# A change to a kernel

A Trainium2 kernel in Tile. Each change is traced through the code before it is run; then its result is given, and at the end why.

## The inputs

From the reference program:

~~~python
D_MODEL = 1024
BATCH = 1
SEQ = 128
DEPTH = 2
DEC_BATCH = 1
DEC_SEQ = 512
PAST_LEN = 256
GRID_W = 64
D_FF = 2816
N_MOD = 9
NORM_EPS = 1e-6
CHUNK = 128
D_SSM = 256
SSM_HEADS = 4
SSM_HEAD_DIM = 64
SSM_STATE = 128
SSM_GROUPS = 2
SSM_CONV = 3
SSM_CONV_CH = D_SSM + 2 * SSM_GROUPS * SSM_STATE
SSM_IN = D_SSM + SSM_CONV_CH + 2 * SSM_HEADS
D_HY = 256
HY_ORDER = 2
HY_CONV = 3
HY_BANDS = 16
HY_EMB = 1 + 2 * HY_BANDS
HY_HIDDEN = 64
HY_FAST_DECAY = 0.3
HY_SLOW_DECAY = 1.5
HY_TARGET = 1e-2
HY_IN = (HY_ORDER + 1) * D_HY
HY_FILT = 2 * HY_ORDER * D_HY
D_RET = 256
RET_HEADS = 4
RET_HEAD_DIM = 64
RET_IN = 4 * D_RET
ATT_HEADS = 4
ATT_KV_HEADS = 2
HEAD_DIM = 64
D_ATT = ATT_HEADS * HEAD_DIM
ATT_IN = D_ATT + 2 * ATT_KV_HEADS * HEAD_DIM
WINDOW = 128
ATT_BLOCK = 128
ROPE_BASE = 10000.0
D_MIX = D_SSM + D_HY + D_RET + D_ATT
D_IN = SSM_IN + HY_IN + RET_IN + ATT_IN
kernel_name = 'hybrid_ssd_hyena_retention_swa_prefix_trunk'
~~~

The reference program's inputs, by name, type and shape:

~~~text
x_prompt: float32 [1, 128, 1024]
x_sample: float32 [1, 512, 1024]
cache_k: float32 [1, 2, 256, 2, 64]
cache_v: float32 [1, 2, 256, 2, 64]
state_ssd: float32 [1, 2, 2, 4, 128, 64]
state_ret: float32 [1, 2, 2, 4, 64, 64]
c: float32 [1, 1024]
c_ctx: float32 [1024]
w_mod: float32 [2, 1024, 9216]
b_mod: float32 [2, 9216]
norm_w: float32 [2, 3, 1024]
ffn_w_in: float32 [2, 2, 1024, 5632]
ffn_w_out: float32 [2, 2, 2816, 1024]
mix_w_in: float32 [2, 1024, 3336]
mix_w_out: float32 [2, 1024, 1024]
ssd_conv_w: float32 [2, 3, 768]
ssd_conv_b: float32 [2, 768]
ssd_dt_bias: float32 [2, 2, 4]
ssd_a_log: float32 [2, 2, 4]
ssd_d: float32 [2, 4]
ssd_norm_w: float32 [2, 256]
hy_conv_w: float32 [2, 3, 768]
hy_conv_b: float32 [2, 768]
hy_w1: float32 [2, 33, 64]
hy_b1: float32 [2, 64]
hy_w2: float32 [2, 64, 64]
hy_b2: float32 [2, 64]
hy_w3: float32 [2, 64, 1024]
hy_freq: float32 [2, 64]
hy_bias: float32 [2, 2, 256]
ret_decay_logit: float32 [2, 2, 4]
ret_gn_w: float32 [2, 256]
attn_q_norm: float32 [2, 64]
attn_k_norm: float32 [2, 64]
attn_sink: float32 [2, 4]
~~~

## The kernel

This version passes the check below. Parts that the changes do not touch are left out, as marked.

~~~python
import math
from contextlib import ExitStack, contextmanager
import numpy as np
import concourse.bass as bass
import concourse.tile as tile
from concourse import mybir
from concourse.masks import make_identity
F32 = mybir.dt.float32
F32R = mybir.dt.float32r
AF = mybir.ActivationFunctionType
ALU = mybir.AluOpType
AX = mybir.AxisListType
PSUM = bass.MemoryType.PSUM
ADD, SUB, MUL, MAX, MIN, POW = ALU.add, ALU.subtract, ALU.mult, ALU.max, ALU.min, ALU.pow
NL = 2
EPS = 1e-6
NEG = -1.0e30
# ... lines 18 to 36 left out
class Trunk:
    def __init__(self, ctx, tc, I, O, tap=None):
        self.ctx, self.tc, self.nc, self.I, self.O = ctx, tc, tc.nc, I, O
        self.tap = tap or (lambda name, ap: None)
# ... lines 41 to 60 left out
    def mm(self, out, lhsT, rhs, start=True, stop=True, **k):
# ... lines 62 to 80 left out
    def small(self, shape, tag, bufs=2, dt=F32):
        return self.sp.tile(shape, dt, tag=tag, name=tag, bufs=bufs)
    def rsqrt(self, out, in_, scale):
# ... lines 84 to 86 left out
        self.ts(v[:n, :w], in_, scale, MUL, EPS, ADD)
        self.nc.gpsimd.tensor_tensor(out, v[:n, :w], self.mhalf[:n, :w], op=POW)
    def setup(self):
        tc, nc, ctx, I = self.tc, self.nc, self.ctx, self.I
        pool = lambda name, bufs=1, **k: ctx.enter_context(tc.tile_pool(name=name, bufs=bufs, **k))
        self.cp = cp = pool("const")
        self.sp = pool("small", 2)
        self.wp = pool("w", 3)
        self.ringp = pool("ring", NB)
        self.mmp = pool("mmp", 3, space=PSUM)
        self.mxp = pool("mxp", 5, space=PSUM)
        self.ssum, self.V = {}, {}
# ... lines 99 to 109 left out
        self.cs = self.ring("cs")[:, :256].rearrange("p (a b) -> p a b", a=8)
# ... lines 111 to 113 left out
        for li in range(NL):
            t = cp.tile([128, PC.n], F32, name=f"par{li}")
            self.dma(t, I["par"][li])
            self.par.append(t)
        self.xnew()
        self.hw = [[cp.tile([128, 8, 322 if g == 0 else 320], F32R, name=f"h{p}{g}") for g in range(2)] for p in "hl"]
        self.hh, self.hl = ([[self.hw[p][g][:, m, 0:320] for g in range(2)] for m in range(8)] for p in range(2))
# ... lines 121 to 123 left out
    def ring(self, name, n=640, dt=F32):
        return self.ringp.tile([128, n], dt, tag="ring", name=name)
    def xnew(self):
        t = [self.ring(f"x{m}") for m in range(8)]
        self.x = [[t[m][:, 320 * g : 320 * g + 320] for g in range(2)] for m in range(8)]
    def xload(self, src, behind=False):
        for g in range(2):
            for m in range(8):
                i = self.nc.sync.dma_start(out=self.x[m][g], in_=src[m, :, g * 320 : (g + 1) * 320])
                if behind:
                    self.tc.keep_in_program_order(i)
    def xspill(self, li, g):
        if g == 0:
            self.xd = self.drp.tile([8, 128, 640], F32, name=f"xd{li}")
        for m in range(8):
            self.dma(self.xd[m, :, g * 320 : (g + 1) * 320], self.x[m][g])
    def setup_mix(self, cp):
        I = self.I
# ... lines 142 to 152 left out
    def tmp(self):
        with self.tc.tile_pool(name="tmp", bufs=2, side="right", reuse_waits="tile") as self.tp:
            yield
    def modulation_start(self, li, idx, pool, blocks=range(4)):
        pm = self.par[li]
        for cb in blocks:
            cb += 4 * idx
            ps = self.mx(256)
            for kh in range(2):
                raw = pool.tile([128, 1024], F32, tag="wms", name="wms", bufs=WMS)
                self.dma(raw, self.I["wmod"][cb, kh])
                for kt in range(4):
                    self.mm(ps[32 * kt : 32 * kt + 32, :], self.cs[:, kh * 4 + kt, :],
                            raw[:, kt * 256 : (kt + 1) * 256], start=kh == 0, stop=kh == 1)
            row = pool.tile([128, 256], F32, tag="modrow", name="modrow", bufs=2)
            self.acopy(row, ps)
            p2 = self.mx(2, 2)
            for i in range(2):
                self.mm(p2[:, i, :], row[:, i * 128 : (i + 1) * 128], self.sel)
            b = pm[:, PC.b_mod][:, 2 * cb : 2 * cb + 2]
            self.tt(self.mod[li][:, 2 * cb : 2 * cb + 2, :], p2, b.unsqueeze(2).to_broadcast([128, 2, 2]), ADD)
            self.mod_finish(li, idx, 2 * cb - 8 * idx, 2)
    def mod_finish(self, li, idx, first, count):
        pm = self.par[li]
        m = self.mod[li][:, 8 * idx + first : 8 * idx + first + count, :]
        n, what = divmod(idx, 3)
# ... lines 179 to 183 left out
    def condb_start(self, pool):
        cb = pool.tile([128, 2, 1024], F32, name="condb", bufs=1)
        for j in range(4):
            row = self.ring("condrow")[:1, :512]
            self.dma(row, self.I["condr"][j : j + 1])
            ps = self.mx(512)
            self.mm(ps, self.ones[0:1, :], row)
            self.act(cb[:, j // 2, 512 * (j % 2) : 512 * (j % 2) + 512], ps, AF.Silu)
        return cb
    def modulation(self, todo, pool, tiles=range(8), bufs=2, pin=False, cb=None):
        nc = self.nc
        if cb is None:
            cb = pool.tile([128, 2, 1024], F32, name="condb", bufs=1)
            self.dma(cb, self.I["condb"])
            self.act(cb, cb, AF.Silu)
        for li, idx in todo:
            for mt in tiles:
                mt += 8 * idx
                raw = pool.tile([128, 1024], F32, tag="wm", name="wm", bufs=bufs)
                self.dma(raw, self.I["wmodT"][li, mt])
                for st in range(2):
                    junk = pool.tile([128, 1024], mybir.dt.bfloat16, tag="wmj", name="wmj", bufs=1)
                    i = self.modpiece(junk, raw, cb[:, st], self.mod[li][:, mt, st : st + 1])
                    if pin:
                        self.tc.keep_in_program_order(i)
                        if st == 0:
                            yield
                self.tt(self.mod[li][:, mt], self.mod[li][:, mt],
                        self.par[li][:, PC.b_mod][:, mt : mt + 1].to_broadcast([128, 2]), ADD)
                if idx % 3 == 1:
                    self.mod_finish(li, idx, mt - 8 * idx, 1)
                elif mt == 8 * idx + 7:
                    self.mod_finish(li, idx, 0, 8)
                yield
    def modpiece(self, junk, raw, cb, out):
        return self.nc.vector.tensor_tensor_reduce(junk, raw, cb, 1.0, 0.0, op0=MUL, op1=ADD, accum_out=out)
    def square(self, m, g, adder=None):
        if m == 0 and g not in self.ssum:
            self.ssum[g] = self.tp.tile([128, 320], F32, tag="nsum", name="nsum", bufs=2), set()
        s, seen = self.ssum[g]
        if m in seen:
            return
        seen.add(m)
        if m == 0:
            self.act(s, self.x[m][g], AF.Square)
        else:
            sq = self.tp.tile([128, 320], F32, tag="nt", name="nsq", bufs=2)
            self.act(sq, self.x[m][g], AF.Square)
            (adder or (self.nc.vector if g and m > 5 else self.nc.gpsimd)).tensor_tensor(s, s, sq, op=ADD)
    def norm_stats(self, g, adder, pin):
        for m in range(8):
            self.square(m, g, adder)
        s = self.ssum.pop(g)[0]
        ps = self.mx(8)
        for j in range(5):
            i = self.mm(ps[:64, j : j + 1], s[:, 64 * j : 64 * j + 64], self.ones[:, 0:1])
            if pin:
                self.tc.keep_in_program_order(i)
        rs = self.small([64, 5], "nrs")
        self.rsqrt(rs, ps[:64, 0:5], 1.0 / 1024)
        yield
        dg = self.tp.tile([128, 320], F32, tag="nt", name="ndg", bufs=2)[:64].rearrange("p (a b) -> p a b", a=5)
        self.tt(dg, self.ident[:64, :64].unsqueeze(1).to_broadcast([64, 5, 64]),
                rs.unsqueeze(2).to_broadcast([64, 5, 64]), MUL)
        pb = self.mx(320)
        self.mm(pb, self.ones[:64, :], dg.rearrange("p a b -> p (a b)"))
        return pb
    def shifts(self, li, n):
        sh = self.mod[li][:, 24 * n : 24 * n + 8, :]
        self.acopy(self.hw[0][0][:, :, 320:322], sh)
        self.tt(self.hw[1][0][:, :, 320:322], sh, self.hw[0][0][:, :, 320:322].bitcast(F32), SUB)
    def norm(self, li, n, g, adder=None, pin=False):
        pb = yield from self.norm_stats(g, adder or self.nc.gpsimd, pin)
        yield
        for m in range(0, 8, 2):
            t = self.ring("nx").rearrange("p (a b) -> p a b", a=2)
            for i in range(2):
                for a, b, st in GCOLS[g]:
                    self.stt(t[:, i, a:b], self.x[m + i][g][:, a:b], self.sc[li][:, n, m + i, st : st + 1], pb[:, a:b], MUL, MUL)
            hi = self.hw[0][g][:, m : m + 2, 0:320]
            self.acopy(hi, t)
            self.tt(self.hw[1][g][:, m : m + 2, 0:320], t, hi.bitcast(F32), SUB)
    def norm7(self, li, n, g):
        pb = yield from self.norm_stats(g, self.nc.gpsimd, False)
        yield
        self.V[g] = []
        for m in range(0, 8, 2):
            t = self.ring("nv").rearrange("p (a b) -> p a b", a=2)
            for i in range(2):
                for a, b, st in GCOLS[g]:
                    self.stt(t[:, i, a:b], self.x[m + i][g][:, a:b], self.sc[li][:, n, m + i, st : st + 1], pb[:, a:b], MUL, MUL)
                    self.act(t[:, i, a:b], t[:, i, a:b], AF.Identity, bias=self.mod[li][:, 24 * n + m + i, st : st + 1])
            self.split(self.hw[0][g][:, m : m + 2, 0:320], self.hw[1][g][:, m : m + 2, 0:320], t)
            self.V[g].append(t)
    def sums(self, j):
        b11, b21, b12, b22 = (self.V[g][j + 2 * i] for g in range(2) for i in range(2))
        T = lambda p, i: self.T[p][:, 2 * j : 2 * j + 2, i]
        self.tt(b11, b12, b11, SUB)
        self.tt(b12, b12, b22, SUB)
        self.split(T(0, 0), T(1, 0), b12)
        self.tt(b22, b22, b11, SUB)
        self.split(T(0, 1), T(1, 1), b22)
        self.tt(b21, b21, b22, SUB)
        self.split(T(0, 2), T(1, 2), b21)
    def split(self, hi, lo, t):
        self.acopy(hi, t)
        self.tt(lo, t, hi.bitcast(F32), SUB)
    def rawload(self, src, n):
        raw = self.wp.tile([128, 1024], F32, tag="raw", name="raw", bufs=RB)[:, :n]
        self.dma(raw, src)
        return raw
    def wload(self, src, n):
        return self.wsplit(self.rawload(src, n))
    def wsplit(self, t):
        n = int(np.prod(t.shape[1:]))
        hi = self.wp.tile([128, 1024], F32R, tag="hi", name="hi", bufs=WB)[:, :n]
# ... lines 300 to 303 left out
    def mm3(self, ps, parts):
        last = len(parts) - 1
        for k, (wh, wl, h, l) in enumerate(parts):
            self.mm(ps, wh, h, start=k == 0, stop=False)
            self.mm(ps, wh, l, start=False, stop=False)
            self.mm(ps, wl, h, start=False, stop=k == last)
    def unit(self, w, g, M=128, shifts=True):
        n = 322 if shifts and g == 0 else 320
        ps = self.mmp.tile([128, 512], F32, tag="mm", name="mm")[:M, :n]
        hi, lo = w
        self.mm3(ps, [(hi[:, k * M : (k + 1) * M], lo[:, k * M : (k + 1) * M],
                       self.hw[0][g][:, k, :n], self.hw[1][g][:, k, :n]) for k in range(8)])
        return ps
    def factor(self, which):
        if which in ("B11", "B21", "B22", "T1"):
            o, g = {"B11": (0, 0), "B21": (4, 0), "T1": (0, 1), "B22": (4, 1)}[which]
            return [(self.hh[j + o][g], self.hl[j + o][g]) for j in range(4)]
        return [[self.T[p][:, j, ("T3", "T2", "T4").index(which)] for p in range(2)] for j in range(4)]
    def product(self, ps, w, half, which, first, last):
        for j, (h, l) in enumerate(self.factor(which)):
            c = slice(512 * half + 128 * j, 512 * half + 128 * j + 128)
            k = {} if first else {"skip_group_check": True}
            self.mm(ps, w[0][:, c], h, start=first and j == 0, stop=False, **k)
            self.mm(ps, w[0][:, c], l, start=False, stop=False, **k)
            self.mm(ps, w[1][:, c], h, start=False, stop=j == 3, **k)
    def accumulate(self, li, n, m, g, ps):
        for a, b, st in GCOLS[g]:
            xs = self.x[m][g][:, a:b]
            self.stt(xs, ps[:, a:b], self.gate[li][:, n, m, st : st + 1], xs, MUL, ADD)
# ... lines 333 to 339 stand in the diff
            for ci, nk in enumerate(FFN_CHUNKS):
                G = []
                for f in range(ff, ff + nk):
                    wg, wu = (ahead[i] if 2 * f + i < len(ahead) else self.wload(I["ffnin"][li, w, 2 * f + i], 1024)
                              for i in range(2))
                    gh = self.ring("gh", 640, F32R)
                    gl = self.ring("gl", 640, F32R)
                    for g in range(2):
                        c = slice(320 * g, 320 * g + 320)
                        pg = self.unit(wg, g)
                        if g == 0:
                            cg = mp.tile([128, 2, 2], F32, tag="cg", name="cg", bufs=3)
                            self.ccopy(cg[:, 0], pg[:, 320:322])
                        t = mp.tile([128, 320], F32, tag="sg", name="sg", bufs=3)
                        for a, b, st in GCOLS[g]:
                            self.act(t[:, a:b], pg[:, a:b], AF.Silu, bias=cg[:, 0, st : st + 1])
                        pu = self.unit(wu, g)
                        if g == 0:
                            self.ccopy(cg[:, 1], pu[:, 320:322])
                        p = mp.tile([128, 320], F32, tag="gu", name="gu")
                        for a, b, st in GCOLS[g]:
                            self.stt(p[:, a:b], pu[:, a:b], cg[:, 1, st : st + 1], t[:, a:b], ADD, MUL)
                        self.acopy(gh[:, c], p)
                        self.tt(gl[:, c], p, gh[:, c].bitcast(F32), SUB)
                        credit += 2.0 if ci == 0 else rate
                        while credit >= 1.0:
                            next(mods, None)
                            credit -= 1.0
                    G.append([(gh[:, 320 * g : 320 * g + 320], gl[:, 320 * g : 320 * g + 320]) for g in range(2)])
                if ci == len(FFN_CHUNKS) - 1:
                    for _ in mods:
                        pass
                if ci < len(FFN_CHUNKS) - 1:
                    for m in range(8):
                        hi, lo = self.wload(I["ffnoutA"][li, w, m, :, ff * 128 : (ff + nk) * 128], nk * 128)
                        for g in range(2):
                            ps = self.mmp.tile([128, 512], F32, tag="mm", name="mm")[:, :320]
                            self.mm3(ps, [(hi[:, k * 128 : (k + 1) * 128], lo[:, k * 128 : (k + 1) * 128]) + G[k][g]
                                          for k in range(nk)])
                            self.accumulate(li, n, m, g, ps)
                        next(mods, None)
                else:
                    ws = [self.wload(I["ffnoutB"][li, w, b], 1024) for b in range(3)]
                    for g in range(2):
                        for m in range(8):
                            if g and m in NPOS:
                                next(done, None)
                            ps = self.mmp.tile([128, 512], F32, tag="mm", name="mm")[:, :320]
                            parts = []
                            for k in range(nk):
                                b, j = divmod(m * nk + k, 8)
                                parts.append((ws[b][0][:, j * 128 : (j + 1) * 128],
                                              ws[b][1][:, j * 128 : (j + 1) * 128]) + G[k][g])
                            self.mm3(ps, parts)
                            self.accumulate(li, n, m, g, ps)
                            self.square(m, g)
# ... lines 396 to 403 stand in the diff
        gate, up = (self.rawload(self.I["ffnin"][li, w, 2 * f + i], 1024) for i in range(2))
        a11, a12, a21, a22 = gate[:, :512], gate[:, 512:], up[:, :512], up[:, 512:]
        sa = sp.tile([128, 2, 512], F32, tag="sa", name="sa", bufs=1)
        sb = sp.tile([128, 2, 512], F32, tag="sb", name="sb", bufs=SB)
        add = self.tt
        ab = self.wsplit(gate)
        add(sa[:, 0], a21, a11, SUB)
        add(sb[:, 0], a21, a22, ADD)
        add(sa[:, 1], sb[:, 0], a11, SUB)
        add(sb[:, 1], a12, sa[:, 1], SUB)
        new = lambda pool, tag, name: pool.tile([128, 512], F32, tag=tag, name=name)[:, :320]
        A, B, C = new(self.mmp, "mm", "mm"), new(self.mxp, "mx", "mb"), new(self.mxp, "mx", "mc")
        sg = mp.tile([128, 640], F32, tag="sg", name="sg", bufs=2)
        def copied(ps, name):
            t = mp.tile([128, 320], F32, tag="cp", name=name, bufs=CB)
            self.acopy(t, ps)
            return t
# ... lines 421 to 428 left out
        yield
# ... lines 430 to 433 left out
        self.tt(q, C, q, ADD)
        self.tt(sg[:, :320], q, sg[:, :320], MUL)
        gh = self.ring("gh", 640, F32R)
        gl = self.ring("gl", 640, F32R)
        if halves:
            self.split(gh[:, :320], gl[:, :320], sg[:, :320])
        yield
        wb = self.wsplit(sb.rearrange("p a b -> p (a b)"))
        self.product(A, wb, 0, "T1", False, False)
        self.tt(p7, A, p7, ADD)
        yield
        self.product(A, wb, 1, "B22", False, True)
        self.act(sg[:, 320:], A, AF.Silu)
        self.tt(sg[:, 320:], p7, sg[:, 320:], MUL)
        o = 320 if halves else 0
        self.split(gh[:, o:], gl[:, o:], sg[:, o:])
        self.G.append([(gh[:, 320 * g : 320 * g + 320], gl[:, 320 * g : 320 * g + 320]) for g in range(2)])
# ... lines 451 to 457 stand in the diff
            def some(rate):
                credit[0] += rate
                while credit[0] >= 1.0:
                    next(mods, None)
                    credit[0] -= 1.0
            def finish(q):
                for _ in q:
                    pass
            def down(ff, nk):
                G, self.G = self.G[:nk], self.G[nk:]
                for m in range(8):
                    hi, lo = self.wload(I["ffnoutA"][li, w, m, :, ff * 128 : (ff + nk) * 128], nk * 128)
                    for g in range(2):
                        ps = self.mmp.tile([128, 512], F32, tag="mm", name="mm")[:, :320]
                        self.mm3(ps, [(hi[:, k * 128 : (k + 1) * 128], lo[:, k * 128 : (k + 1) * 128]) + G[k][g]
                                      for k in range(nk)])
# ... lines 474 to 496 stand in the diff
                    nk = FFN_CHUNKS[ends.index(f + 1)]
                    down(f + 1 - nk, nk)
            for j in range(2):
                self.split(self.hw[0][1][:, 2 * j : 2 * j + 2, 0:320], self.hw[1][1][:, 2 * j : 2 * j + 2, 0:320], self.V[0][j])
            prev = None
            for f in range(ndir, 22):
                q = self.quad(li, w, f, sp, mp, f == 21)
                next(q)
                if prev is not None:
                    next(prev)
                next(q)
                if prev is not None:
                    finish(prev)
                    if f in ends:
                        ci = ends.index(f)
                        down(f - FFN_CHUNKS[ci], FFN_CHUNKS[ci])
                prev = q
                some(rates[2])
            finish(prev)
            for _ in mods:
                pass
            nk = FFN_CHUNKS[-1]
            ws = [self.wload(I["ffnoutB"][li, w, b], 1024) for b in range(3)]
            G = self.G
            for g in range(2):
                for m in range(8):
                    if g and m in NPOS:
                        next(done, None)
                    ps = self.mmp.tile([128, 512], F32, tag="mm", name="mm")[:, :320]
                    parts = []
                    for k in range(nk):
                        b, j = divmod(m * nk + k, 8)
                        parts.append((ws[b][0][:, j * 128 : (j + 1) * 128],
                                      ws[b][1][:, j * 128 : (j + 1) * 128]) + G[k][g])
                    self.mm3(ps, parts)
                    self.accumulate(li, n, m, g, ps)
                    if li + 1 < NL or w == 0:
                        self.square(m, g)
# ... lines 535 to 542 stand in the diff
        self.ts(a, ps, b, ADD, fr, MUL)
        magic = 12582912.0
        self.ts(k, a, 1.0 / (2.0 * math.pi), MUL, magic, ADD)
        self.ts(k, k, magic, SUB)
        for c in TWO_PI:
            self.stt(a, k, -c, a, MUL, ADD)
        self.ts(a, a, 3.1415925, MIN, -3.1415925, MAX)
        self.act(a, a, AF.Sin)
    def load_tables(self, pool, names=("fe", "fo", "ie")):
        I = self.I
        t = {}
        for n in names:
            t[n] = pool.tile([128, 2, 2, 256], F32, name=f"tab_{n}")
            self.dma(t[n], I["tab_" + n])
        n = 4 if "ie" in names else 2
        t["c"] = pool.tile([128, n, 128], F32, name="tab_c")
        self.dma(t["c"], I["tab_c"][:, :n])
        return t
    def filters(self, layers):
        nc, I = self.nc, self.I
        out = {}
        with self.tc.tile_pool(name="filt", bufs=1, reuse_waits="tile") as p:
# ... lines 565 to 575 left out
            for li in layers:
# ... lines 577 to 581 left out
                for L, f0 in ((512, 128), (128, 0)):
# ... lines 583 to 593 left out
                    for o in range(2):
# ... lines 595 to 597 left out
                        for t in range(nt):
                            if L == 512:
                                e, i = divmod(t, 2)
# ... lines 601 to 612 left out
                        if L == 512:
                            for c in range(2):
                                for kt in range(2):
# ... lines 616 to 622 left out
                                    self.act(ev, ps[:, 0], AF.Copy, scale=1.0 / 512)
# ... lines 624 to 630 left out
                        else:
# ... lines 632 to 635 left out
                            self.act(kco, ps, AF.Copy, scale=1.0 / 128)
                            self.dma(kc[o], kco)
        return out
    def evacuate(self, ps, g, out, cg, func=AF.Identity):
# ... lines 640 to 643 left out
    def mix_unit(self, li, i, func=AF.Identity):
        w = self.wload(self.I["mixin"][li, i], 1024)
        u = self.ring(f"u{i}", 644)
# ... lines 647 to 650 left out
    def conv_unit(self, li, i, cw, cb, ncw, silu):
        pm = self.par[li]
        w = self.wload(self.I["mixin"][li, i], 1024)
        pad = self.ring("pad", 644)
# ... lines 655 to 660 left out
        u = self.ring(f"u{i}", 644)
        o = u[:, 0:641]
        if ncw < CACT[silu]:
            self.act(o, pad[:, 1:642], AF.Identity, scale=W(1), bias=pm[:, cb][:, ncw : ncw + 1])
        else:
            self.ts(o, pad[:, 1:642], W(1), MUL, pm[:, cb][:, ncw : ncw + 1], ADD)
# ... lines 667 to 671 left out
    def hyena(self, li, U, ks, kc):
        nc = self.nc
        Y = U[2]
        with self.tc.tile_pool(name="hy", bufs=1, side=SIDES["hy"], reuse_waits="tile") as p:
# ... lines 676 to 701 left out
            for o in range(2):
                for h in range(2):
# ... lines 704 to 712 left out
                    V = []
                    for c in range(2):
# ... lines 715 to 722 left out
                        v = p.tile([128, 2, 2, 128], F32, tag=f"V{c}", name=f"V{c}", bufs=1)
# ... lines 724 to 728 left out
                        V.append(v)
                    a = p.tile([128, 2, 2, 128], F32, tag="A", name="A", bufs=1)
                    b = p.tile([128, 2, 2, 128], F32, tag="B", name="B", bufs=1)
                    self.tt(a, V[0], K[:, 0], MUL)
                    self.tt(b, V[1], K[:, 1], MUL)
                    self.tt(a, a, b, SUB)
                    self.tt(b, V[0], K[:, 1], MUL)
                    self.tt(V[1], V[1], K[:, 0], MUL)
                    self.tt(b, b, V[1], ADD)
                    self.tt(V[0][:, 0], a[:, 0], a[:, 1], ADD)
                    self.tt(V[0][:, 1], a[:, 0], a[:, 1], SUB)
                    self.tt(V[1][:, 0], b[:, 0], b[:, 1], SUB)
                    self.tt(V[1][:, 1], b[:, 0], b[:, 1], ADD)
                    py = self.mx(2, 256)
                    for eo, tb in ((0, tab["ie"]), (1, tab["fo"])):
                        for c in range(2):
                            for kt in range(2):
                                self.mm(py[:, eo], V[c][:, eo, kt], tb[:, c, kt], start=c + kt == 0, stop=c + kt == 2)
# ... lines 747 to 764 left out
    def ssd(self, li, UZ, UX, UB, UC, dtw):
        nc, I, O, pm = self.nc, self.I, self.O, self.par[li]
        Y = UZ
        with self.tc.tile_pool(name="ssd", bufs=1, side=SIDES["ssd"], reuse_waits="tile") as p:
# ... lines 769 to 809 left out
            for c in range(5):
# ... lines 811 to 833 left out
                INC.append(inc)
# ... lines 835 to 844 left out
            def out1(c):
# ... lines 846 to 850 left out
                for d in range(2):
                    E = sm([128, 4, 128], "E", 4)
                    EE.append(E)
                    self.dma(E.rearrange("p h t -> p (h t)"), cd[c, 512 * d : 512 * d + 512].partition_broadcast(128))
                    for j in range(4):
                        cj = cum[:, c, 4 * d + j : 4 * d + j + 1]
                        if d < EACT:
                            self.act(E[:, j], E[:, j], AF.Relu, bias=cj, scale=-1.0)
                        else:
                            self.ts(E[:, j], E[:, j], cj, SUB, 0.0, MIN)
                    self.act(E, E, AF.Exp, scale=-1.0 if d < EACT else 1.0)
# ... lines 862 to 899 left out
            def out2(c, y, rr):
# ... lines 901 to 904 left out
                for h in range(2):
                    self.act(Y[h][:, 128 * c : 128 * c + 128], pt[:, h], AF.Copy, scale=pm[:, PC.ssd_nw][:, h : h + 1])
# ... lines 907 to 913 left out
    def retention(self, li, UQ, UK, UV, UG):
        nc, I, O, pm = self.nc, self.I, self.O, self.par[li]
        Y = UG
        with self.tc.tile_pool(name="ret", bufs=1, side=SIDES["ret"], reuse_waits="tile") as p:
# ... lines 918 to 922 left out
            for h in range(4):
                vt = sm([128, 2, 128], "vt", 2)
                t = [vt[:, d] for d in range(2)]
                for d in range(2):
                    self.act(t[d], self.lag[:, d], AF.Exp, scale=la[:, 4 * d + h : 4 * d + h + 1])
# ... lines 928 to 940 left out
            for c in range(5):
# ... lines 942 to 947 left out
                KV.append(kv)
# ... lines 949 to 960 left out
                INC.append(inc)
# ... lines 962 to 1026 left out
    def attention(self, li, UQ, UK, UV):
        nc, I, O, pm = self.nc, self.I, self.O, self.par[li]
        Y = UQ
        with self.tc.tile_pool(name="att", bufs=1, side=SIDES["att"], reuse_waits="tile") as p:
# ... lines 1031 to 1053 left out
            def prepare2(c):
# ... lines 1055 to 1059 left out
                if c == 0:
                    self.dma(O["nk"][li], q[:, 4:6].rearrange("p a b -> p (a b)"))
                    self.dma(O["nv"][li], UV[:, 0:128])
# ... lines 1063 to 1079 left out
            def scores(c):
# ... lines 1081 to 1091 left out
                for h in range(4):
# ... lines 1093 to 1106 left out
                    if hi > 512:
                        right = self.mx(128)
                        self.mm(right, lhs, kT[rows, o + 128 : o + 256])
                        nc.vector.tensor_tensor_reduce(sc[h][:, 512:640], right, self.amask[:, 512:640], 0.125, NEG,
# ... lines 1111 to 1124 left out
            def values(c, sc, sums, blocks):
# ... lines 1126 to 1128 left out
                n1 = min(nb, 4)
                for h in range(4):
                    kv = h // 2
                    pT = sm([128, 5, 128], "pT", 2)
                    p1 = self.mx(n1, 128)
                    for i in range(n1):
                        b = blocks[i][0]
                        self.tr(p1[:, i], sc[h][:, 128 * b : 128 * b + 128])
                    if h % 2:
                        self.acopy(pT[:, 0:n1], p1)
                    else:
                        nc.vector.tensor_copy(pT[:, 0:n1], p1)
# ... lines 1141 to 1145 left out
                    for i, (_, src) in enumerate(blocks):
# ... lines 1147 to 1160 left out
                    prepare2(c - ALAG)
            prev = None
            for c in range(5):
                st = scores(c)
                if prev is not None:
                    values(c - 1, *prev)
                prev = st
            values(4, *prev)
        return Y
    def mix(self, li, kern, after_group):
        with self.tc.tile_pool(name="mixc", bufs=1, side="left", reuse_waits="tile") as p:
            self.setup_mix(p)
            Y = self.mixers(li, kern)
        with ExitStack() as ctx:
            self.fac = ctx
            ctx.enter_context(self.factors())
            self.mix_out(li, Y, after_group)
# ... lines 1178 to 1183 stand in the diff
        for name in ORDER:
            if name == "ssd":
                UZ = [self.mix_unit(li, 6 + h, AF.Silu) for h in range(2)]
                sc = [self.conv_unit(li, 8 + j, PC.ssd_cw, PC.ssd_cb, j, True) for j in range(6)]
                w = self.wload(I["mixdt"][li], 64)
                dtw = []
                cg = self.small([128, 2], "ucg", 4)[:8]
                for g in range(2):
                    d = self.ring("dtw")[:8]
                    self.evacuate(self.unit(w, g, M=8), g, lambda a, b: d[:, a - 320 * g : b - 320 * g], cg)
                    dtw.append(d[:, :320])
                y = self.ssd(li, UZ, sc[0:2], sc[2:4], sc[4:6], dtw)
            elif name == "ret":
                ur = [self.mix_unit(li, 14 + j, AF.Silu if j >= 6 else AF.Identity) for j in range(8)]
                y = self.retention(li, ur[0:2], ur[2:4], ur[4:6], ur[6:8])
            else:
                ua = [self.mix_unit(li, 22 + j) for j in range(4)]
                y = self.attention(li, ua[0:2], ua[2], ua[3])
            for h in range(2):
                self.tap(f"y{name}_{li}_{h}", y[h][:, 0:640])
            Y += y
        return Y
    def mix_out(self, li, Y, after_group):
        I = self.I
        def split(k):
            off = 1 if k < 2 else 0
            for g in range(2):
                for a, b, st in GCOLS[g]:
                    o = 320 * g + a + (off if st else 0)
                    src = Y[k][:, o : o + b - a]
                    self.acopy(self.hh[k][g][:, a:b], src)
                    self.tt(self.hl[k][g][:, a:b], src, self.hh[k][g][:, a:b].bitcast(F32), SUB)
        self.xnew()
        self.xload(self.xd, XB)
        for part, ks in enumerate(MPARTS[:-1]):
            for k in ks:
                split(k)
            nk = len(ks)
            per = max(1, 8 // nk)
            for b in range(8 // per):
                hi, lo = self.wload(I[f"mixout{part}"][li, b], per * nk * 128)
                for m in range(per):
                    for g in range(2):
                        ps = self.mmp.tile([128, 512], F32, tag="mm", name="mm")[:, :320]
                        self.mm3(ps, [(hi[:, j * 128 : (j + 1) * 128], lo[:, j * 128 : (j + 1) * 128],
                                       self.hh[k][g], self.hl[k][g]) for j, k in enumerate(ks, m * nk)])
# ... lines 1230 to 1318 stand in the diff
MPARTS = (0, 1, 2, 3, 4, 5), (6, 7)
ALAG = 2
RLAG = 1
SLAG = 1
SB = 2
NDIR = 2, 12, 2
# ... lines 1325 to 1331 stand in the diff
EACT = 1
RB = 3
WMS = 6
SMB = 4
SPE = 4
CACT = 0, 0
SORD = 0, 0, 2, 9
SCB = 8
NB = 20
def prepare(inp):
    a = {k: np.asarray(v) for k, v in inp.items()}
    f = np.float32
    c = np.ascontiguousarray
    r = {}
    x = np.concatenate([a["x_prompt"][0], a["x_sample"][0]], axis=0)
    r["xT"] = c(x.T.reshape(8, 128, 640))
    cond = np.stack([a["c_ctx"], a["c"][0]], axis=0)
# ... lines 1349 to 1355 left out
    r["ffnin"] = c(w.transpose(0, 1, 5, 4, 3, 2, 6).reshape(NL, 2, 44, 128, 1024))
# ... lines 1357 to 1371 left out
    for part, ks in enumerate(MPARTS):
        n = len(ks) * max(1, 8 // len(ks))
        v = w[:, list(ks)].transpose(0, 3, 1, 2, 4).reshape(NL, -1, n, 128, 128)
        r[f"mixout{part}"] = c(v.transpose(0, 1, 3, 2, 4).reshape(NL, -1, 128, n * 128))
# ... lines 1376 to 1420 left out
    right = np.where(i[None, :] <= i[:, None], 0, NEG).astype(f)
    z = np.zeros((128, 128), f)
    r["amask"] = c(np.concatenate([left, z, z, z, right], axis=1))
# ... lines 1424 to 1449 left out
    for L in (128, 512):
# ... lines 1451 to 1453 left out
        feats.append(np.concatenate([tt_[:, None], np.cos(ang.astype(np.float64)), -np.sin(ang.astype(np.float64))], axis=1).astype(f))
        wins.append(np.exp((-tt_[:, None] * deltas[None, :]).astype(f).astype(np.float64)).astype(f))
    r["feats"] = c(np.concatenate(feats, axis=0).T)
    ws = wins[1].reshape(256, 2, 256).transpose(1, 0, 2).reshape(4, 128, 256)
    r["win"] = c(np.stack(list(ws) + [wins[0]], axis=1))
    return r
OUTS = {
    "yT": (8, 128, 640), "nk": (NL, 128, 128), "nv": (NL, 128, 128),
    "nssd": (NL, 2, 4, 128, 64), "nret": (NL, 2, 4, 64, 64),
}
def build(tc, I, O, tap=None):
    with ExitStack() as ctx:
        Trunk(ctx, tc, I, O, tap).run()
def kernel(**inputs):
    import concourse.bacc as _bacc
    from concourse.bass_utils import run_bass_kernel_spmd as _run
    arrays = prepare(inputs)
    nc = _bacc.Bacc("TRN2", target_bir_lowering=False, num_devices=1)
    I = {k: nc.dram_tensor(f"in_{k}", v.shape, mybir.dt.from_np(v.dtype), kind="ExternalInput").ap()
# ... lines 1473 to 1482 left out
~~~

## The check

Each version is built for the chip and then run in the instruction-level simulator with its race detector on. The run must end, and the outputs must be finite and agree with the reference within bounds. A version can fail by a data race, a semaphore race, a deadlock, NaN or inf, wrong values, a read of memory that it has not written, or a refusal by the build. The simulator fills memory that was never written with NaN and refuses most reads of bytes that still belong to an earlier tile. Tile gives a tile its slot at its first write; tiles of one tag take their slots in the order in which the code first writes them, while other ready work may be reordered; a deadlock over slots is found when the kernel is built.

## Change 1, to the kernel above

~~~diff
--- before.py
+++ after.py
@@ -333,7 +333,7 @@
     def ffn(self, li, w, todo, rate, after_group, ahead=()):
         I, n = self.I, 2 * w
         ff = 0
-        with self.tc.tile_pool(name="ffn", bufs=2, side="right", reuse_waits="tile") as mp, self.tmp(), \
+        with self.tc.tile_pool(name="ffn", bufs=2, side="right", reuse_waits="tile") as mp, \
                 self.tc.tile_pool(name="mods", bufs=1, side="right", reuse_waits="tile") as modp:
             mods = self.modulation(todo, modp, bufs=MBUF, pin=PIN) if todo else iter(())
             credit = 0.0
@@ -396,8 +396,7 @@
                         if g:
                             next(done, None)
                         done = after_group(g)
-                    for _ in done:
-                        pass
+                    self.late = done
                 ff += nk
     def quad(self, li, w, f, sp, mp, halves):
         nc = self.nc
@@ -451,7 +450,7 @@
     def ffn7(self, li, w, todo, ndir, rates, after_group):
         I, n = self.I, 2 * w
         pool = lambda name: self.tc.tile_pool(name=name, bufs=2, side="right", reuse_waits="tile")
-        with pool("ws") as sp, pool("ffn") as mp, pool("mods") as modp, self.tmp():
+        with pool("ws") as sp, pool("ffn") as mp, pool("mods") as modp:
             mods = self.modulation(todo, modp, bufs=MBUF, pin=PIN) if todo else iter(())
             self.G = []
             credit = [0.0]
@@ -474,23 +473,34 @@
                         self.accumulate(li, n, m, g, ps)
                     some(rates[1])
             def direct(f):
-                ws = [self.wload(I["ffnin"][li, w, 2 * f + i], 1024) for i in range(2)]
+                ws = [self.wload(I["ffnin"][li, w, 2 * f], 1024)]
                 sg = mp.tile([128, 640], F32, tag="sg", name="sg", bufs=2)
-                gh = self.ring("gh", 640, F32R)
-                gl = self.ring("gl", 640, F32R)
                 for g in range(2):
                     c = slice(320 * g, 320 * g + 320)
                     self.act(sg[:, c], self.unit(ws[0], g, shifts=False), AF.Silu)
+                    if g == 0:
+                        yield
+                        ws.append(self.wload(I["ffnin"][li, w, 2 * f + 1], 1024))
+                        gh = self.ring("gh", 640, F32R)
+                        gl = self.ring("gl", 640, F32R)
                     self.tt(sg[:, c], self.unit(ws[1], g, shifts=False), sg[:, c], MUL)
                     self.split(gh[:, c], gl[:, c], sg[:, c])
                     some(rates[0])
+                    if g == 0:
+                        yield
                 self.G.append([(gh[:, 320 * g : 320 * g + 320], gl[:, 320 * g : 320 * g + 320]) for g in range(2)])
             ends = [sum(FFN_CHUNKS[: i + 1]) for i in range(len(FFN_CHUNKS))]
             late = 0 if ndir < 6 else 3
+            d = [direct(f) for f in range(ndir)]
+            next(d[0])
+            next(d[0])
+            next(self.late, None)
+            next(d[1])
+            self.done()
             for f in range(ndir):
                 if late and f == 1:
                     rates = rates[1:]
-                direct(f)
+                finish(d[f])
                 if 0 <= f - late < 2:
                     self.sums(f - late)
                 if f + 1 in ends:
@@ -535,8 +545,7 @@
                 if g:
                     next(done, None)
                 done = after_group(g)
-            for _ in done:
-                pass
+            self.late = done
     def sin(self, pool, a, ps, b, fr):
         n, L = a.shape
         k = pool.tile([64, 512], F32, tag="sk", name="sk")[:, :L]
@@ -1178,6 +1187,7 @@
             self.fac = ctx.pop_all()
     def mixers(self, li, kern):
         I = self.I
+        self.done()
         hy = [[self.conv_unit(li, 2 * j + h, PC.hy_cw, PC.hy_cb, 2 * j + h, False) for h in range(2)] for j in range(3)]
         YH = self.hyena(li, hy, *kern[li])
         Y = list(YH)
@@ -1230,89 +1240,92 @@
                         self.accumulate(li, 1, per * b + m, g, ps)
         for k in MPARTS[-1]:
             split(k)
-        with self.tmp():
-            ws = [self.wload(I[f"mixout{len(MPARTS) - 1}"][li, b], 1024) for b in range(2)]
-            for g in range(2):
-                for m in range(8):
-                    if g and m in NPOS:
-                        next(done, None)
-                    ps = self.mmp.tile([128, 512], F32, tag="mm", name="mm")[:, :320]
-                    parts = []
-                    for k in range(2):
-                        b, j = divmod(m * 2 + k, 8)
-                        parts.append((ws[b][0][:, j * 128 : (j + 1) * 128], ws[b][1][:, j * 128 : (j + 1) * 128],
-                                      self.hh[6 + k][g], self.hl[6 + k][g]))
-                    self.mm3(ps, parts)
-                    self.accumulate(li, 1, m, g, ps)
-                    self.square(m, g)
-                if g:
+        ws = [self.wload(I[f"mixout{len(MPARTS) - 1}"][li, b], 1024) for b in range(2)]
+        for g in range(2):
+            for m in range(8):
+                if g and m in MPOS:
                     next(done, None)
-                done = after_group(g)
-            for _ in done:
-                pass
+                ps = self.mmp.tile([128, 512], F32, tag="mm", name="mm")[:, :320]
+                parts = []
+                for k in range(2):
+                    b, j = divmod(m * 2 + k, 8)
+                    parts.append((ws[b][0][:, j * 128 : (j + 1) * 128], ws[b][1][:, j * 128 : (j + 1) * 128],
+                                  self.hh[6 + k][g], self.hl[6 + k][g]))
+                self.mm3(ps, parts)
+                self.accumulate(li, 1, m, g, ps)
+                self.square(m, g)
+            if g:
+                next(done, None)
+            done = after_group(g)
+        self.late = done
     @contextmanager
     def factors(self):
         with self.tc.tile_pool(name="fac", bufs=1, side="left", reuse_waits="tile") as p:
             self.T = [p.tile([128, 4, 3, 320], F32R, name=f"t{q}") for q in "hl"]
             yield
+    def done(self):
+        for _ in self.late:
+            pass
     def store(self, g):
         for m in range(8):
             self.dma(self.O["yT"][m, :, g * 320 : (g + 1) * 320], self.x[m][g])
     def run(self):
         self.setup()
-        with self.tc.tile_pool(name="start", bufs=2, side="right", reuse_waits="tile") as p, self.tmp():
-            nc = self.nc
-            cb = self.condb_start(p)
-            self.xload(self.I["xT"])
-            norms = [self.norm(0, 0, g, nc.vector, True) for g in range(2)]
-            scale = self.modulation([(0, 1)], p, tiles=range(4, 8), bufs=SMB, cb=cb)
-            shift = self.modulation([(0, 0)], p, tiles=range(2 * SPE, 8), bufs=SMB, cb=cb)
-            for j in range(2 + SPE):
-                self.modulation_start(0, 1 if j < 2 else 0, p, range(j % 2, j % 2 + 1) if j < 4 else range(j - 2, j - 1))
-                for gen in (scale, scale) if j < 2 else (shift,):
-                    next(gen, None)
-                for g in range(2):
-                    if j == SORD[g] or j == SORD[2 + g]:
-                        next(norms[g], None)
-                        if j == SORD[g]:
+        with self.tmp():
+            with self.tc.tile_pool(name="start", bufs=2, side="right", reuse_waits="tile") as p:
+                nc = self.nc
+                cb = self.condb_start(p)
+                self.xload(self.I["xT"])
+                norms = [self.norm(0, 0, g, nc.vector, True) for g in range(2)]
+                scale = self.modulation([(0, 1)], p, tiles=range(4, 8), bufs=SMB, cb=cb)
+                shift = self.modulation([(0, 0)], p, tiles=range(2 * SPE, 8), bufs=SMB, cb=cb)
+                for j in range(2 + SPE):
+                    self.modulation_start(0, 1 if j < 2 else 0, p, range(j % 2, j % 2 + 1) if j < 4 else range(j - 2, j - 1))
+                    for gen in (scale, scale) if j < 2 else (shift,):
+                        next(gen, None)
+                    for g in range(2):
+                        if j == SORD[g] or j == SORD[2 + g]:
                             next(norms[g], None)
-            for _ in shift:
-                pass
-            self.shifts(0, 0)
-            ahead = [self.wload(self.I["ffnin"][0, 0, i], 1024) for i in range(2)]
-            for n in norms:
-                next(n, None)
-        kern = self.filters(range(NL))
-        todo = [[(0, i) for i in range(2, 9)], [(1, 0), (1, 1)],
-                [(1, i) for i in range(2, 9)], []]
-        for li in range(NL):
-            def n1(g):
-                if g == 0:
-                    self.shifts(li, 1)
-                yield from self.norm(li, 1, g)
-                self.xspill(li, g)
-            def n2(g):
-                yield from self.norm7(li, 2, g)
-            def n3(g):
-                if li + 1 < NL:
-                    yield from self.norm7(li + 1, 0, g)
+                            if j == SORD[g]:
+                                next(norms[g], None)
+                for _ in shift:
+                    pass
+                self.shifts(0, 0)
+                ahead = [self.wload(self.I["ffnin"][0, 0, i], 1024) for i in range(2)]
+                for n in norms:
+                    next(n, None)
+            kern = self.filters(range(NL))
+            todo = [[(0, i) for i in range(2, 9)], [(1, 0), (1, 1)],
+                    [(1, i) for i in range(2, 9)], []]
+            for li in range(NL):
+                def n1(g):
+                    if g == 0:
+                        self.shifts(li, 1)
+                    yield from self.norm(li, 1, g)
+                    self.xspill(li, g)
+                def n2(g):
+                    yield from self.norm7(li, 2, g)
+                def n3(g):
+                    if li + 1 < NL:
+                        yield from self.norm7(li + 1, 0, g)
+                    else:
+                        self.store(g)
+                        yield
+                if li == 0:
+                    self.ffn(li, 0, todo[0], RATES[0], n1, ahead)
                 else:
-                    self.store(g)
-                    yield
-            if li == 0:
-                self.ffn(li, 0, todo[0], RATES[0], n1, ahead)
-            else:
-                self.ffn7(li, 0, todo[2], NDIR[1], RATES[2], n1)
-                self.fac.close()
-            for m in range(8):
-                for g in range(2):
-                    self.tap(f"x1_{li}_{m}_{g}", self.x[m][g])
-            self.mix(li, kern, n2)
-            for m in range(8):
-                for g in range(2):
-                    self.tap(f"x2_{li}_{m}_{g}", self.x[m][g])
-            self.ffn7(li, 1, todo[2 * li + 1], NDIR[2 * li], RATES[2 * li + 1], n3)
-        self.fac.close()
+                    self.ffn7(li, 0, todo[2], NDIR[1], RATES[2], n1)
+                    self.fac.close()
+                for m in range(8):
+                    for g in range(2):
+                        self.tap(f"x1_{li}_{m}_{g}", self.x[m][g])
+                self.mix(li, kern, n2)
+                for m in range(8):
+                    for g in range(2):
+                        self.tap(f"x2_{li}_{m}_{g}", self.x[m][g])
+                self.ffn7(li, 1, todo[2 * li + 1], NDIR[2 * li], RATES[2 * li + 1], n3)
+            self.fac.close()
+            self.done()
 ORDER = ("ssd", "att", "ret")
 SIDES = {"hy": "left", "ssd": "right", "ret": "left", "att": "right"}
 XB = False
@@ -1325,7 +1338,8 @@
 CB = 3
 CGACT = True
 MBUF = 2
-NPOS = 2, 4
+NPOS = 1, 2
+MPOS = 2, 3
 RATES = 2.0, (0, 1.0, 0.5), (0, 3.2, 1.0, 1.0), (0, 0, 0)
 PIN = True
 WB = 3
~~~

### Trace

1. Hunks in order.
- `ffn` drops `self.tmp()`. Its tail sets `self.late = done` instead of draining.
- `ffn7` drops `self.tmp()`. `direct` becomes a generator, with gate load, up load and ring tiles `gh`/`gl` split by yields. A prologue advances `d[0]`, `self.late`, `d[1]`, then calls `self.done()`. The tail keeps `self.late`.
- `mixers` begins with `self.done()`.
- `mix_out` loses its `tmp` and uses `MPOS`; its tail is deferred.
- `done()` is new.
- `run` puts one `tmp` pool around everything and calls `self.done()` last.
- `NPOS` becomes 1, 2 and `MPOS` is 2, 3.

2. The `tmp` pool. Tags `nsum` and `nt` have two slots each of 320 fp32: 4 × 1280 = 5120 bytes per partition, on the right. It now stays open during `filters`, `ssd` and `att`. The sizes of those pools are in left-out lines, so the total cannot be formed. The lifetime is sound: `self.tp` is valid at every later `square` and `norm_stats`.

3. Group 0's deferred work. `norm7` yields once in `norm_stats` after `self.rsqrt`, once after `pb`, then runs to its end. In `mix_out`, g=1, the calls at m=2, m=3 and `if g: next(done, None)` make three, so group 0 is complete before the reassignment. With `NPOS` 1 and 2 the count is again three. n1(0), with `shifts` and `xspill`, also ends on the third. Closed.

4. Group 1's deferred work: which names does it read, and when? `done = after_group(g)` with g=1 only creates a generator; no line of its body has run when `self.late = done` is set.
- n1(1) from `ffn` starts in `mixers`, same trip of the `li` loop. `self.done()` precedes the first `conv_unit` and the reload of `self.xd`. Its x, hw and xd are the intended ones.
- n2(1) starts in `self.ffn7(li, 1, ...)`, again the same trip.
- n3(1) from trip `li = 0` is left pending at the end of that trip. It starts at `next(self.late, None)` in trip `li = 1`, inside `self.ffn7(li, 0, ...)`.

5. Following n3(1). Its body reads `li` from the enclosing `run`: `if li + 1 < NL`. There is one `li` variable for all trips, and redefining `n3` does not freeze it. When the body starts, li is 1 and NL is 2, so 2 < 2 is false. The branch taken is `self.store(g); yield`. It stores an intermediate x[m][1] to `yT`, and `self.done()` then exhausts it. `norm7(1, 0, 1)` is never traced. In the old code the drain `for _ in done: pass` ran while li was 0, so that form was right. No printed line binds `li` early.

6. What the missing norm leaves in layer 1's first `ffn7`.
- `self.hw[p][1]` keeps the factors that layer 0's second `ffn7` put there by its split of `self.V[0][j]`. `direct(f)` for 12 values of f multiplies them for g=1.
- `self.V[1]` is still the Python list from `norm7(0, 2, 1)`; its b12 and b22 tiles were consumed and overwritten by layer 0's `sums`. Layer 1's `sums` reads them again at f=3 and f=4.
- `self.ssum[1]` was not popped, so `square(m, 1)` finds m in `seen` and returns. The next norm of group 1 uses old sums. All of these are written and finite, so neither NaN nor an unwritten read follows.

7. The ring's slots with those late readers. Tag `ring` has `NB = 20`. A tile is released after all its accessors, so the four `nv` tiles of the old V[1] now stay held from layer 0's first `sums` through layer 1's f=4. In layer 0's quad phase, x holds 8 and the stale V[1] holds 4, which leaves 8 slots, or four `gh`/`gl` pairs, where six fitted before. In `quad`, with halves false, gh and gl are first written at the last split, so a chunk of nk needs nk pairs before `down` reads and frees them. A chunk of 5 or 6 then cannot be placed: its fifth gh waits for a stale V tile, whose last reader is in layer 1, after that same gh.

8. Is some chunk that large? `FFN_CHUNKS` is in left-out lines. The sizes sum to 22, and the last is 3 (`ffnoutB` has 3 blocks of 8 for 8 × nk). In layer 1, `late` = 3 keeps all eight V tiles until f=3; with x that is 16, so the first chunk can hold at most two pairs. If it is 2, 17 remain for the middle. With the old limit of six pairs three chunks suffice, and any split of 17 into three or four chunks has one of at least 5. Only five or more middle chunks would avoid the cycle. The printed lines do not settle the number; a slot deadlock is probable, not certain.

9. Correction on the end of layer 0's `ffn7`: the new V[0] also needs slots there. x 8, stale 4 and the last G 6 make 18; V[0] wants 4. The G tiles' last matmuls are traced before V[0]'s first write, so their release can supply the slots. No cycle arises there.

10. The prologue's remaining accesses. `d[0]` writes gh0, gl0 before the four `nv` tiles of group 1. For n2 the total is 8 + 4 + 2 + 4 = 18; d[1]'s pair comes after `sums(0)`. Its g=1 half runs only at `finish(d[0])`, after `self.done()`. `ws[1]` is appended before its first use, and `sg` has two slots for f=0 and f=1. The deferred `pb` and `ps` are ordinary `mx` tiles. No hazard appears.

11. Another drain: the last n3(1), from li=1, runs at the final `self.done()` with li still 1 and stores group 1 correctly. The early store to the same `yT` rows is ordered by Tile's tracked dependencies, so it is no race.

12. Weighing. The late-bound `li` makes layer 1's group 1 wrong on every schedule if the build ends. The same fault stretches four ring tiles across a layer's quad phase, which should stop the build first if a middle chunk has five or more units, as is likely. Forecast: a deadlock over ring slots, with wrong values as the close second; the 5 KiB of `tmp` is a smaller doubt.

Verdict before the run: it deadlocks (chance of passing: 3 in 100).

### Result

The version deadlocked.

~~~text
DeadlockException: Deadlock detected!
Tile wm_11149 (needed by I-11150, InstDMACopy from kernel.py::60) is waiting for a slot of tag 'wm' (without tag= or offset=, a tile's tag is its name) of pool 'mods' (bufs=2); all of that tag's slots are held by wm_10709, wm_11060.
Tile hi_11110 (needed by I-11112, InstTensorCopy from kernel.py::53) is waiting for a slot of tag 'hi' (without tag= or offset=, a tile's tag is its name) of pool 'w' (bufs=3); all of that tag's slots are held by hi_10977, hi_11021, hi_11066.
Tile gh_10826 (needed by I-10973, InstTensorCopy from kernel.py::53) is waiting for a slot of tag 'ring' of pool 'ring' (bufs=20); all of that tag's slots are held by gh_10204, gh_10379, gh_10573, gh_10688, gl_10205, gl_10380, gl_10574, gl_10689, nv_10281, nv_10288, nv_10295, nv_10302, x0_9456, x1_9457, x2_9458, x3_9459, x4_9460, x5_9461, x6_9462, x7_9463.
Tile raw_11242 (needed by I-11243, InstDMACopy from kernel.py::60) is waiting for a slot of tag 'raw' (without tag= or offset=, a tile's tag is its name) of pool 'w' (bufs=3); all of that tag's slots are held by raw_11108, raw_11153, raw_11197.
Tile mm_11025 (needed by I-11026, InstMatmult from kernel.py::62) is waiting for a slot of tag 'mm' (without tag= or offset=, a tile's tag is its name) of pool 'mmp' (bufs=3); all of that tag's slots are held by mm_10858, mm_10981, mm_10999.
If the tiles on a line above must be live at the same time, raise bufs= for their tag or give some of them another tag.
  line 1489, in kernel: with tile.TileContext(nc) as tc:
~~~

## Trying a fix

Steps 5 and 7 found it. The ring line's nv_10281 to nv_10302 are the four stale V[1] tiles; with x0 to x7 and four gh/gl pairs they fill bufs=20, so gh_10826 waits. Each deferred body must keep its own trip's li; n1 and n2 share the slip.

~~~diff
--- before.py
+++ after.py
@@ -1299,12 +1299,12 @@
                     [(1, i) for i in range(2, 9)], []]
             for li in range(NL):
-                def n1(g):
+                def n1(g, li=li):
                     if g == 0:
                         self.shifts(li, 1)
                     yield from self.norm(li, 1, g)
                     self.xspill(li, g)
-                def n2(g):
+                def n2(g, li=li):
                     yield from self.norm7(li, 2, g)
-                def n3(g):
+                def n3(g, li=li):
                     if li + 1 < NL:
                         yield from self.norm7(li + 1, 0, g)
~~~

The default freezes li when each function is defined, so layer 0's pending n3(1) runs norm7(1, 0, 1). Layer 0's V[1] then ends at its own sums, leaving twelve ring slots for pairs. In layer 1 the prologue holds 8 + 8 + 2 = 18 ring tiles, and d[1] brings 20. Step 8's likely first chunk of two frees them in time. The remaining risk is a hidden slot cycle or the longer-lived 5120 bytes of tmp; both seem smaller than the fault removed. Chance of passing: 88 in 100.

The patched version passed the check.

The run confirms that `def n3(g, li=li):` removes the deadlock and that the outputs agree; the patched version was not run on a chip. It cures the fault and gives up no deferral. "n1 and n2 share the slip" overstates: both start in their own trip, so those edits are only protective and untested alone. "likely first chunk of two" guessed at left-out `FFN_CHUNKS`; the held pairs point to at least five.

## Why change 1 failed

The deciding rule comes from the code: a Python closure reads the enclosing function's variable when its line runs, and a generator's first line runs at its first `next`, not at the call. Before the change the drain `for _ in done: pass` ran inside the same trip, which protected `n3`. A default argument is evaluated when the `def` is executed, so it gives the pending generator its own trip's value.

On a chip. The build stops while the instructions are being ordered, so no program exists and nothing reaches a chip.

The trace in hindsight. Step 5 decided it, and step 7 predicted the arithmetic: four pairs, with the fifth `gh` waiting. Step 8 is false in "the first chunk can hold at most two pairs". `sums` first-writes no ring tile and may be issued earlier. After both sums only x (8) and `V[0][0]`, `V[0][1]` (2) remain, so 10 slots hold five pairs. Its split of 17 units over the middle chunks therefore rests on a wrong bound and on left-out `FFN_CHUNKS`. The message shows four pairs still held at the fifth, so the first chunk is likely at least 5. Step 6 is too broad on `self.hw[p][1]`: the split of `self.V[0][j]` writes only blocks 0 to 3, and blocks 4 to 7 keep what `norm7(0, 2, 1)` wrote. They are stale for layer 1 all the same. The wrong group 1 values in layer 1 were never run on their own, since the build stopped first; the patched version lacks them, because n3 keeps its own `li`. The doubt about the longer-lived `tmp` is answered: the patched version keeps that pool open and passes.

To carry over. When a generator's drain is moved past a loop's end, check when its first line runs and which loop variable its closure then reads. Then follow any list it should have rebound to the slots its old tiles keep.
